# A change to a kernel

A Trainium2 kernel in raw Bass. Each change is traced through the code before it is run; then its result is given, and at the end why.

## The inputs

From the reference program:

~~~python
D_MODEL = 1024
BATCH = 1
SEQ = 256
DEPTH = 1
HEAD_DIM = 64
A_GROUPS = 4
A_WIDTH = A_GROUPS * HEAD_DIM
CHUNK = 128
B_HEADS = 6
B_WIDTH = B_HEADS * HEAD_DIM
DIL_PAIRS = ((128, 1), (512, 4), (2048, 16))
C_HEADS_PER_GROUP = 2
C_GROUPS = len(DIL_PAIRS)
C_HEADS = C_GROUPS * C_HEADS_PER_GROUP
C_WIDTH = C_HEADS * HEAD_DIM
C_DILATIONS = tuple(d for (w, d) in DIL_PAIRS for _ in range(C_HEADS_PER_GROUP))
N_OFFSETS = DIL_PAIRS[0][0] // DIL_PAIRS[0][1] + 1
MIX_WIDTH = A_WIDTH + B_WIDTH + C_WIDTH
IN_WIDTH = 2 * A_WIDTH + 3 * B_WIDTH + 3 * C_WIDTH
Q_BLOCK = 128
D_FF = 2816
CONV_WIDTH = 3
ROPE_THETA = 10000.0
EPS = 1e-6
N_MOD = 6
DEPTH_2 = 2
GRID_W = 64
N_HEADS = 16
N_KV_HEADS = 4
HEAD_DIM_2 = D_MODEL // N_HEADS
GROUP = N_HEADS // N_KV_HEADS
ATTN_QKV = N_HEADS * HEAD_DIM_2 + 2 * N_KV_HEADS * HEAD_DIM_2
GLA_HEADS = 4
GLA_DK = D_MODEL // 2 // GLA_HEADS
GLA_DV = D_MODEL // GLA_HEADS
GLA_QK = GLA_HEADS * GLA_DK
GLA_V = GLA_HEADS * GLA_DV
def setup_inputs(seed=0):
    out = dict(first_inputs(seed))
    for name, value in second_inputs(seed + 1).items():
        if name != "x":
            out[name + "_2"] = value
    return out
def setup_inputs(seed=0):
    import zlib
    import numpy as np
    out = dict(_drawn_inputs(seed))
    spreads = {}
    factors = {'g_sgu': 3.627,
     'conv_b': 2.971,
     'attn_q_norm_2': 8.0,
     'attn_k_norm_2': 6.744,
     'gla_b_gate_2': 3.091,
     'gla_out_norm_2': 3.114}
    for name, (base, spread) in spreads.items():
        noise = np.random.default_rng([zlib.crc32(name.encode()), seed]).standard_normal(out[name].shape)
        drawn = base * np.exp(spread * noise) if base else spread * noise
        out[name] = __import__('jax').numpy.asarray(drawn.astype(out[name].dtype))
    for name, factor in factors.items():
        out[name] = (out[name] * factor).astype(out[name].dtype)
    return out
~~~

## The kernel

This version passes the check below. Parts that the changes do not touch are left out, as marked.

~~~python
from contextlib import ExitStack
import numpy as np
import concourse.bass as bass
from concourse import mybir
ALU = mybir.AluOpType
ACT = mybir.ActivationFunctionType
AX = mybir.AxisListType
F32 = mybir.dt.float32
F32R = mybir.dt.float32r
P = 128
D = 1024
S = 256
KT = D // P
# ... lines 14 to 20 left out
CHUNK = KT * S
RAW_SLOTS = 4
SPLIT_SLOTS = 3
# ... lines 24 to 33 left out
FIRST_CHUNKS = 4
# ... lines 35 to 50 left out
ROWS = [
# ... lines 52 to 87 left out
    out["after"], out["twice"] = np.tile(k > q, (1, TT)), np.tile(1.0 + (k == q), (1, TT))
    out["scan_fwd"] = np.broadcast_to(t % P != 0, (P, S))
    out["scan_bwd"] = np.broadcast_to(t % P != P - 1, (P, S))
    inv = (f(10000.0) ** (-np.arange(0, HD, 2, dtype=f) / f(HD))).astype(f)
    out["inv_freq"] = (np.where(r % 32 < 16, -1.0, 1.0) * inv[16 * (r % 64 // 32) + r % 16])[:, None]
    out["eps"] = np.full((P, 1), EPS)
    out["one"] = np.ones((P, 1))
    return np.ascontiguousarray(np.concatenate([np.asarray(out[n], f) for n in CONST_W], 1))
def weight_stream():
# ... lines 97 to 103 stand in the diff
        s += [("out", n)] + [ada.pop(0) for _ in range(ADA_BESIDE_OUT[n])]
    s += [("gate", 0), ("val", 0)] + ada
    for i in range(1, FF_STEPS + 1):
        s += [("gate", i), ("val", i)] if i < FF_STEPS else []
        s += [("down", i - 1)]
    s += [("qkv", n) for n in range(6)]
    s += [("wo", n) for n in range(4)]
    for layer in range(2):
        if layer == 1:
            s += [("gla", n) for n in range(13)]
# ... lines 114 to 118 left out
STREAM = weight_stream()
LOAD_OF = {key: n for n, key in enumerate(STREAM)}
SPLITS = [key for key in STREAM if key[0] != "ada"]
SPLIT_OF = {key: n for n, key in enumerate(SPLITS)}
def schedule():
    ada = [("ada", p, q) for p in range(2, 6) for q in range(4)]
# ... lines 125 to 141 stand in the diff
                  ("win_c", 4), ("win_c", 5), ("win_d", 1), ("split", 1, 3), ("stick_c", 2), ("mod", 3),
                  ("win_d", 2), ("split", 1, 4), ("split", 1, 5), ("split", 1, 6), ("split", 1, 7)]}
    for n in range(FIRST_CHUNKS, 11):
        s.append(("in", n))
        s += [ada.pop(0) for _ in range(ADA_BESIDE[n])]
        s += extra.get(n, [])
    s.append(("gains", 1))
    for n in range(4):
        s += [("mod", 4)] if n == 3 else []
        s += [("project", "out", n)] + [ada.pop(0) for _ in range(ADA_BESIDE_OUT[n])]
    s += [("gains", 2), ("ada", 5, 0), ("root", 1), ("quarters", 1), ("ada", 5, 1), ("total", 1), ("ada", 5, 2),
          ("scaled", 1), ("ada", 5, 3)]
    for i in range(FF_STEPS + 1):
        s += [("ff_up", i)] if i < FF_STEPS else []
        s += [("mod", 5), ("gains", 3)] if i == 1 else []
# ... lines 157 to 172 left out
    for layer in range(2):
        i = 4 + 2 * layer
        if layer == 1:
            s += [("unscaled", 5)] + [("squares", 5, n) for n in range(4)]
            s += [("gla", 0), ("gla", 1, 0), ("quarters", 5), ("gla", 1, 1), ("total", 5)]
            s += [("gla_in", 0), ("gla_in", 1), ("gla", 2), ("gla_in", 2), ("logits", 0), ("gla", 3), ("gate", 0),
                  ("gla_in", 3), ("gla", 4), ("gate", 1), ("gla_in", 4), ("logits", 1), ("gla", 5),
                  ("keys", 0), ("r_cols", 5), ("gate", 2), ("gla_in", 5)]
            s += [("gla", 6), ("keys", 1), ("gate", 3), ("gla_in", 6), ("gla", 7), ("keys", 2), ("mix", 0),
                  ("gla_in", 7), ("keys", 3), ("gla", 8), ("mix", 1), ("gla_in", 8), ("gla", 9), ("gla_in", 9), ("mixed", 0),
                  ("mix", 2), ("mixed", 1), ("gla", 10), ("gla_in", 10), ("head_sum", 0), ("head_sum", 1),
                  ("head_root", 0), ("head_root", 1), ("mixed", 2), ("mix", 3), ("head_norm", 0), ("head_norm", 1)]
            s += [("silu", j) for j in range(4)] + [("gla", 11), ("gla_in", 11), ("mixed", 3), ("silu", 4), ("silu", 5)]
            s += [("head_gate", j) for j in range(4)] + [("split", 7, k) for k in range(4)]
            s += [("gla", 12), ("gla_in", 12), ("silu", 6), ("silu", 7), ("head_sum", 2), ("head_sum", 3),
# ... lines 188 to 190 left out
        s += [("unscaled", i)] + [("squares", i, n) for n in range(4)] + [("mlp_up", layer, 0), ("quarters", i)]
        s += [("mlp_up", layer, 1, 0), ("total", i), ("mlp_act", layer, 0), ("mlp_up", layer, 1, 1)]
        for n in range(1, MLP_STEPS + 1):
            s += [("mlp_up", layer, n)] if 1 < n < MLP_STEPS else []
# ... lines 195 to 204 left out
LAST_USE = {0: ("in", 10), 1: ("out", 3), 2: ("val", FF_STEPS - 1), 3: ("qkv", 5), 4: ("wo", 3),
            5: ("mlp_in", 0, MLP_STEPS - 1), 6: ("gla", 12), 7: ("gla_out", 3), 8: ("mlp_in", 1, MLP_STEPS - 1)}
FIRST_USE = {("out", 0), ("gate", 0), ("qkv", 0), ("mlp_in", 0, 0), ("mlp_in", 1, 0)}
USES = {"in": 0, "out": 1, "gate": 2, "val": 2, "qkv": 3, "gla": 6}
def build(nc, a, out, known):
    marks, banks, counts, sems = {}, {}, {}, {}
    ctx = ExitStack()
    with ctx:
# ... lines 213 to 218 left out
        def mark(name, *event, by=1):
            counts[name] = counts.get(name, 0) + by
            assert (name, *event) not in marks, (name, event)
            marks[(name, *event)] = (name, counts[name])
            return sem(name), by
# ... lines 224 to 226 left out
        def at(*event):
            name, value = (event[0], 1) if known is None else known[0][event]
            return sem(name), value
        raw = sb("raw", [P, RAW_SLOTS, CHUNK])
        w_hi = sb("w_hi", [P, SPLIT_SLOTS, CHUNK], F32R)
        w_lo = sb("w_lo", [P, SPLIT_SLOTS, CHUNK], F32R)
        const = sb("const", [P, CONST_COLS])
        rows = sb("rows", [P, len(ROWS), P])
        cols = sb("cols", [P, N_COLS])
        mod = sb("mod", [P, 48])
        gain = sb("gain", [P, 4, KT])
        c_rep = sb("c_rep", [P, KT, 32])
        ada = sb("ada", [P, 2, D])
# ... lines 240 to 247 left out
        arena = sb("arena", [P, 48 * S])
# ... lines 249 to 269 left out
        def evacuated(*job):
            name = "act_read" if known is not None and ("act_read", *job) in known[0] else "dve_read"
# ... lines 272 to 286 left out
        def bank(*job):
            return psum[0 if known is None else known[1][job]]
        u_t, v_tok, v_nrm = area(0, 2), area(2, 2), area(4, 2)
        bq_t, bk_t = area(6, 3), area(12, 3)
        vals = arena[:, 15 * S:21 * S].rearrange("p (t c) -> p t c", t=TT)
        cqk, cq_t, ck_t = area(21, 6), area(27, 3), area(33, 3)
        w_sp_r = arena[:, 0:2 * S].rearrange("p (g s) -> p g s", g=4)
        w_sp_t = arena[:, 46 * S:48 * S].rearrange("p (g s) -> p g s", g=4)
        angle = area(38, 6)
        b_sp_b = arena[:, 45 * S:46 * S].rearrange("p (m s) -> p m s", m=2)
        def tiles(idx, k):
            return (a_hi[:, k, :], a_lo[:, k, :]) if idx == 7 and k < 4 else (h_hi[:, k, :], h_lo[:, k, :])
        def stick(h):
            if h < 4:
                return arena[:, 21 * S + h * SP3:21 * S + (h + 1) * SP3]
            return work[:, 6 * (h - 4):6 * (h - 4) + 2, :].rearrange("p n s -> p (n s)")[:, 0:SP3]
        def win_p(h):
            return arena[:, 36 * S + h * SP3:36 * S + (h + 1) * SP3]
        def win_pt(h):
            return arena[:, 27 * S + h * SP3:27 * S + (h + 1) * SP3]
# ... lines 307 to 314 left out
        gv = arena[:, 14 * S:22 * S].rearrange("p (t c) -> p t c", t=TT)
# ... lines 316 to 319 left out
        g_last = ada[:, 1, :]
        w_gate = ada[:, 0, :].rearrange("p (n e) -> p n e", n=2)
        x_rows = work[:, :, :].rearrange("p n s -> p (n s)").rearrange("p (t c) -> p t c", t=TT)
        y_rows = raw[:, 0:2, 0:D]
# ... lines 324 to 326 left out
        def pair_small(t, first):
            o = 16 * (t % 2) + 4 * first
            return small[:, o:o + 4]
        def wview(buf, slot, kt):
            return buf[:, slot, :].rearrange("p (k c) -> p k c", k=kt)
        def chunk(buf, slot, key):
            if key == ("gla", 0):
                return wview(buf, slot, KT)[:, :, 0:P].rearrange("p k (g c) -> p k g c", g=4)
            return buf[:, slot, :]
        def chunk_raw(slot, key):
            if key == ("gla", 0):
                return wview(raw, slot, KT)[:, :, 0:32].rearrange("p k (g c) -> p k g c", g=1).broadcast_to([P, KT, 4, 32])
            return raw[:, slot, :]
        QK = 2 * 3 * S
        def banded(buf, slot):
            return buf[:, slot, 0:QK].rearrange("p (n g h i) -> p n g h i", g=2, h=2, i=16)
        def banded_raw(slot):
            return raw[:, slot, 0:QK].rearrange("p (n h g i) -> p n g h i", g=2, h=2, i=16)
# ... lines 345 to 350 stand in the diff
        @block.sync
        def _(sp):
            def column_chunk(w, c0, n=S):
                return w[:, c0:c0 + n].rearrange("(k p) c -> p k c", p=P)
            def row_chunk(w, r0):
                return w[r0:r0 + S, :].rearrange("(k p) c -> p k c", p=P)
            def sources(key):
                kind, n = key[0], key[-1]
                if kind == "ada" and key[1] < 2:
                    return [(0, column_chunk(a["w_ada"][0], key[1] * D + n * S))], KT
                if kind == "ada":
                    return [(0, row_chunk(a["w_ada"][0][:, key[1] * D:(key[1] + 1) * D], n * S))], 2
                if kind == "in":
                    c0 = IN_COLS[n]
                    if isinstance(c0, tuple):
                        return [(j * P, column_chunk(a["w_in"][0], c, P)) for j, c in enumerate(c0)], KT
                    return [(0, column_chunk(a["w_in"][0], c0))], KT
                if kind == "gla" and n == 0:
                    return [(0, column_chunk(a["gla_w_in_2"][0], GLA_IN - 32, 32))], KT
# ... lines 370 to 375 left out
                if kind == "qkv":
                    w = a["attn_w_qkv_2"][0]
                    if n == K_CHUNK or n == V_CHUNK:
                        return [(0, column_chunk(w, D + n * S))], KT
                    c0 = 2 * S * ((n - 2) // 2) + P * ((n - 2) % 2)
                    return [(P * j + HD * e, column_chunk(w, c0 + S * e + HD * j, HD)) for j in range(2) for e in range(2)], KT
                w, c0 = {
                    "out": lambda: (a["w_out"][0], n * S), "gate": lambda: (a["w_up"][0], n * S),
                    "val": lambda: (a["w_up"][0], D_FF + n * S),
                    "gla": lambda: (a["gla_w_in_2"][0], GLA[n] * S),
                    "mlp_in": lambda: (a["mlp_w_in_2"][key[1]], n * S),
                }[kind]()
                return [(0, column_chunk(w, c0))], KT
            def load_rows(j):
                at_row = 0
                for name, n in ROWS[j].items():
                    if name in ("q_norm", "k_norm"):
                        g = a[f"attn_{name}_2"]
                        for e in range(2):
                            sp.dma_start(rows[at_row:at_row + 1, j, e * HD:(e + 1) * HD], g)\
                                .then_inc(*mark(f"rows{j}_landed", name, e, by=16))
                    else:
                        if name == "b_gate":
                            v = a["gla_b_gate_2"][0]
                        elif name.startswith("conv_w"):
                            v = a["conv_w"][0, int(name[-1]):int(name[-1]) + 1]
                        else:
                            v = a[{"norm_mix": "norm_mix_2", "norm_mlp": "norm_mlp_2",
                                   "out_norm": "gla_out_norm_2"}.get(name, name)]
                        v = v.rearrange("(n p) -> n p", p=P) if len(v.shape) == 1 else \
                            v.rearrange("o (n p) -> (o n) p", p=P)
                        sp.dma_start(rows[at_row:at_row + n, j, :], v)\
                            .then_inc(*mark(f"rows{j}_landed", name, by=16))
                    at_row += n
            def load_const(part):
                o, n = CONST_PARTS[part]
                sp.dma_start(const[:, o:o + n], a["const"][:, o:o + n]).then_inc(*mark(f"{part}_landed", 0, by=16))
            def load_positions():
# ... lines 414 to 425 stand in the diff
                       LOAD_OF[("gate", 4)]: lambda: load_const("late_const")}
            load_rows(0)
            load_const("const")
            for n, key in enumerate(STREAM):
                if n in between:
                    between[n]()
                if n >= RAW_SLOTS:
                    old = STREAM[n - RAW_SLOTS]
                    if old[0] == "ada":
                        sp.wait_ge(*at("ada_added", *old[1:]))
                    else:
                        sp.wait_ge(*at("w_lo", SPLIT_OF[old]))
                slot = n % RAW_SLOTS
                if key[0] == "rows_in":
                    for j, (c0, cols_n, o) in enumerate(((IN_COLS[0], 3 * S, 0), (IN_COLS[FIRST_CHUNKS - 1], S, QK))):
                        dst = raw[:, slot, o:o + 2 * cols_n].rearrange("p (k c) -> p k c", k=2)
                        event = (n,) if j else (n, "part", j)
                        sp.dma_start(dst, row_chunk(a["w_in"][0][:, c0:c0 + cols_n], key[1] * S))\
                            .then_inc(*mark(f"raw_landed{slot}", *event, by=16))
                    continue
                if key[0] == "wo":
                    t, c0 = key[1] // 2, 512 * (key[1] % 2)
                    w = a["attn_w_o_2"][0][:, c0:c0 + 512].rearrange("(t e j p) c -> t e p j c", t=2, e=2, j=4)
                    for e in range(2):
                        event = (n,) if e else (n, "part", e)
                        sp.dma_start(wview(raw, slot, 4)[HD * e:HD * e + HD, :, :], w[t, e])\
                            .then_inc(*mark(f"raw_landed{slot}", *event, by=16))
                    continue
                parts, kt = sources(key)
                for j, (c0, src) in enumerate(parts):
                    dst = wview(raw, slot, kt)[:, :, c0:c0 + src.shape[2]]
                    event = (n,) if j == len(parts) - 1 else (n, "part", j)
                    sp.dma_start(dst, src).then_inc(*mark(f"raw_landed{slot}", *event, by=16))
            for t in range(TT):
                sp.wait_ge(*at("y_right", t))
                sp.dma_start(out[0, t * P:(t + 1) * P, 512:D], y_rows[:, t, 512:D])\
                    .then_inc(*mark("out_landed", t, by=16))
            sp.wait_ge(*at("out_landed", TT - 1))
            sp.wait_ge(*at("out_left_landed", TT - 1))
        @block.scalar
        def _(act):
            done = {"hi": 0}
            def weights_upto(n):
                while done["hi"] <= min(n, len(SPLITS) - 1):
                    m = done["hi"]
                    r = LOAD_OF[SPLITS[m]]
                    act.wait_ge(*landed(r))
# ... lines 473 to 481 stand in the diff
                        act.activation(chunk(w_hi, m % SPLIT_SLOTS, SPLITS[m]), chunk_raw(r % RAW_SLOTS, SPLITS[m]),
                                       ACT.Copy).then_inc(*mark("w_hi", m))
                    done["hi"] += 1
            def ahead(key):
                weights_upto(SPLIT_OF[key] + SPLIT_SLOTS - 1)
            def high(idx, k, src, func=ACT.Copy, **kw):
# ... lines 488 to 491 left out
                elif idx == 7 or idx == 8:
                    if k == 4 and idx == 7:
                        act.wait_ge(*at("chunk_used", SPLIT_OF[LAST_USE[6]]))
                    if k in (4, 6) and idx == 8:
                        act.wait_ge(*at("chunk_used", SPLIT_OF[("gla_out", k // 2)]))
                elif k == 0 and idx > 0:
                    act.wait_ge(*at("chunk_used", SPLIT_OF[LAST_USE[idx - 1]]))
                act.activation(tiles(idx, k)[0], src, func, **kw).then_inc(*mark("high", idx, k))
# ... lines 500 to 510 left out
            def quarters(i):
                act.wait_ge(*at("job", "quarter", i))
                n = 2 if i == 2 else 1
                act.activation(work[:, 0:n, :].rearrange("p n s -> p (n s)"), bank("quarter", i)[:, 0:n * S], ACT.Copy)\
                    .then_inc(*mark("act_read", "quarter", i))
            def sums():
                act.wait_ge(*at("job", "sum", 2))
                act.activation(rstd[:, :], bank("sum", 2)[:, 0:S], ACT.Ln, scale=1.0 / (32 * D), bias=cst("eps"))\
# ... lines 519 to 522 left out
                act.activation(spare[:, 0, :], spare[:, 1, :], ACT.Ln, scale=1.0 / (32 * D), bias=cst("eps"))\
# ... lines 524 to 527 left out
            def total(i):
                act.wait_ge(*at("job", "sum", i))
                act.activation(rstd[:, :], bank("sum", i)[:, 0:S], ACT.Ln, scale=1.0 / (32 * D), bias=cst("eps"))\
# ... lines 531 to 533 left out
            def copy(job, dst, func=ACT.Copy, **kw):
                act.wait_ge(*at("job", *job))
                act.activation(dst, bank(*job)[:, 0:S], func, **kw).then_inc(*mark("act_read", *job))
            def setup():
                act.dma_start(x_rows, a["x"][0].rearrange("(t p) c -> p t c", p=P)).then_inc(*mark("x_landed", 0, by=16))
# ... lines 539 to 542 left out
            def ada_sums(p, q):
                if q == 3:
                    act.wait_ge(*at("ada_added", p, 3))
                    if p > 1:
                        act.wait_ge(*(at("job", "mod", p - 2, 3) if p < 4 else at("job", "mod", p - 2)))
                    act.activation(ada[:, p % 2, 0:512], bank("ada", p)[:, :], ACT.Copy).then_inc(*mark("act_read", "ada", p))
            def part(p, q):
                act.wait_ge(*at("ada_added", p, q))
                act.activation(ada[:, p, q * S:q * S + S], bank("ada", p, q)[:, 0:S], ACT.Copy)\
                    .then_inc(*mark("act_read", "ada", p, q))
            def turn_x():
                for j in range(0, 4, 2):
                    act.wait_ge(*at("job", "x", j))
                    act.activation(x_t[:, 2 * j:2 * j + 2, :], bank("x", j)[:, :].rearrange("p (k s) -> p k s", k=2),
                                   ACT.Copy).then_inc(*mark("act_read", "x", j))
# ... lines 558 to 571 left out
            def first(q):
                act.wait_ge(*at("dve_read", "mod", 0, q))
                for k in (2 * q, 2 * q + 1):
                    act.wait_ge(*at("normed", 0, k))
                    high(0, k, y_t[:, k, :], ACT.Identity, bias=mod[:, k:k + 1])
            def scaled(i):
                for k in range(KT):
                    act.wait_ge(*at("normed", i, k))
                    high(SET_OF_NORM[i], k, y_t[:, k, :], ACT.Identity, bias=mod[:, 24 * i + k:24 * i + k + 1])
            def evict(n):
                act.wait_ge(*at("job", "in", n, 1))
                for m in range(2):
                    t = 2 * n + m
                    dst, scale = (cqk[:, t, :], 0.125 if t < 3 else 1.0) if n < 3 else (bq_t[:, t - 6, :], 0.125)
                    act.activation(dst, first_sum(n, m), ACT.Copy, scale=scale).then_inc(*mark("act_read", "in", n, m))
            def take_in(n):
                for m in range(2):
                    job = ("in", n, m)
                    t = 2 * n + m
                    if n == IN_U:
                        act.wait_ge(*at("job", "w_sp", 0))
# ... lines 593 to 613 left out
            def stick_a(h):
# ... lines 615 to 623 left out
            def win_a(h):
# ... lines 625 to 634 left out
            def win_c(h):
                act.wait_ge(*at("job", "win_t", h))
                act.activation(win_pt(h), bank("win_t", h)[:, 0:SP3], ACT.Copy).then_inc(*mark("act_read", "win_t", h))
            def project(kind, n):
                ahead((kind, n))
            def ff_up(i):
                if i == 1:
                    act.wait_ge(*at("ada_added", 5, 3))
# ... lines 643 to 665 left out
                for f in range(2):
                    act.wait_ge(*at("ff_product", i, f))
                    if i >= 2 and f == 0:
                        act.wait_ge(*at("chunk_used", SPLIT_OF[("down", i - 2)]))
# ... lines 670 to 732 left out
            def mlp_up(layer, i, m=0):
                if m == 0:
                    ahead(("mlp_in", layer, i))
                if (layer, i) == (0, 2):
                    act.wait_ge(*at("w_gate_zero", 0))
                    for h in range(4):
                        for j in range(2):
                            r = 32 * h + 16 * j
                            act.dma_start(w_gate[r:r + 16, j, h * P:h * P + P],
                                          a["gla_w_gate_up_2"][0, j][:, h * P:h * P + P])\
                                .then_inc(*mark("w_gate_landed", h, j, by=16))
                    act.dma_start(g_last, a["final_norm_2"].rearrange("(o n) -> o n", o=1).broadcast_to([P, D]))\
                        .then_inc(*mark("g_last_landed", 0, by=16))
            def mlp_act(layer, i):
                for f in range(2):
                    act.wait_ge(*at("dve_read", "mlp_in", layer, i, f))
                    if i >= 2 and f == 0:
                        act.wait_ge(*at("chunk_used", SPLIT_OF[("mlp_out", layer, i - 2)]))
                    act.activation(a_hi[:, 2 * (i % 2) + f, :], ff_g[:, f, :], ACT.Square)\
                        .then_inc(*mark("hidden_hi", "mlp_out", layer, i, f))
            def gla(n, m=0):
# ... lines 754 to 760 left out
            def silu(j):
                act.wait_ge(*at("dve_read", "gla", 9 + j // 2, j % 2))
# ... lines 763 to 780 left out
            def mix(h):
# ... lines 782 to 784 left out
                act.activation(pair[:, h % 2, :, :], bank("pair_fwd", h)[:, :].rearrange("p (t s) -> p t s", t=TT),
                               ACT.Copy).then_inc(*mark("act_read", "pair_fwd", h))
# ... lines 787 to 801 left out
            def down_rows(i):
                ahead(("mlp_out", 1, i))
            def finish():
                act.wait_ge(*at("w_lo", len(SPLITS) - 1))
                for t in range(TT):
# ... lines 807 to 814 left out
                    act.activation(small[:, 70 + t:71 + t], small[:, 66 + t:67 + t], ACT.Ln, scale=1.0 / D,
# ... lines 816 to 824 left out
                    act.dma_start(out[0, t * P:(t + 1) * P, 0:512], y_rows[:, t, 0:512])\
                        .then_inc(*mark("out_left_landed", t, by=16))
            steps = {"setup": setup, "ada": ada_sums, "turn_x": turn_x, "sines": sines, "root": root, "round": round_first, "part": part, "evict": evict, "first": first, "scaled": scaled,
                     "split": split, "silu": silu, "unscaled": unscaled,
                     "squares": squares, "quarters": quarters, "total": total, "in": take_in, "v_norm": v_norm,
                     "stick_a": stick_a, "stick_b": stick_b, "win_a": win_a, "win_b": win_b, "win_c": win_c,
                     "project": project, "heads_out": heads_out, "ff_up": ff_up, "down": down, "qkv": qkv, "q_a": q_a,
                     "sums": sums, "k_a": k_a, "k_b": k_b, "values": values, "q_scale": q_scale, "att_exps": att_exps, "att_b": att_b,
                     "att_y": att_y, "mlp_up": mlp_up, "mlp_act": mlp_act, "gla": gla, "gla_in": gla_in, "gate": gate, "mix": mix,
# ... lines 834 to 838 left out
        def _(dve):
            done = {"lo": 0}
            def weights_lo_upto(n):
                while done["lo"] <= min(n, len(SPLITS) - 1):
                    m = done["lo"]
                    key = SPLITS[m]
                    r = LOAD_OF[key]
                    dve.wait_ge(*landed(r))
                    dve.wait_ge(*at("w_hi", m))
                    if key[0] == "rows_in":
                        low, full, high = banded(w_lo, m % SPLIT_SLOTS), banded_raw(r % RAW_SLOTS), banded(w_hi, m % SPLIT_SLOTS)
                        for h in range(2):
                            dve.tensor_tensor(low[:, :, :, h, :], full[:, :, :, h, :], high[:, :, :, h, :].bitcast(F32),
                                              ALU.subtract).then_inc(*mark("w_lo_banded", m, h))
                        dve.tensor_tensor(w_lo[:, m % SPLIT_SLOTS, QK:CHUNK], raw[:, r % RAW_SLOTS, QK:CHUNK],
                                          w_hi[:, m % SPLIT_SLOTS, QK:CHUNK].bitcast(F32), ALU.subtract).then_inc(*mark("w_lo", m))
                    else:
                        dve.tensor_tensor(chunk(w_lo, m % SPLIT_SLOTS, key), chunk_raw(r % RAW_SLOTS, key),
                                          chunk(w_hi, m % SPLIT_SLOTS, key).bitcast(F32), ALU.subtract)\
                            .then_inc(*mark("w_lo", m))
                    done["lo"] += 1
# ... lines 860 to 866 stand in the diff
                ahead(("mlp_out", 1, i))
            def qkv(n, m=0):
                if n == 0:
                    dve.wait_ge(*at("late_const_landed", 0))
                if m == (1 if n == 3 else 0):
                    ahead(("qkv", n))
            def gla(n, m=0):
                if m == 0:
                    ahead(("gla", n))
            def mlp_up(layer, i, m=0):
                if m == 0:
                    ahead(("mlp_in", layer, i))
# ... lines 879 to 902 left out
            def heads_out(q, half):
                if half == 0:
                    ahead(("wo", q))
# ... lines 906 to 914 left out
            def columns(j):
                dve.wait_ge(*at("job", "rows", j))
                o = COL_AT[next(iter(ROWS[j]))]
                n = sum(ROWS[j].values())
                dve.tensor_copy(cols[:, o:o + n], bank("rows", j)[:, 0:n]).then_inc(*mark("dve_read", "rows", j))
                same(("cols", j), ("dve_read", "rows", j))
            def setup():
                columns(0)
            def turn_x():
# ... lines 924 to 929 left out
            def angles():
# ... lines 931 to 941 left out
                for j, part in enumerate(TWO_PI):
                    dve.wait_ge(*at("reduce", 3 + j))
                    dve.scalar_tensor_tensor(out=angle[:, 4, :], in0=angle[:, 5, :], scalar=-part,
# ... lines 945 to 954 left out
            def mask_w_sp():
                dve.wait_ge(*at("more_const_landed", 0))
                for g in range(4):
                    dve.wait_ge(*at("job", "w_sp", 0))
                    dve.tensor_tensor(w_sp_t[:, g, :], bank("w_sp", 0)[:, g * P:(g + 1) * P], cst("upto"), ALU.mult)\
                        .then_inc(*(mark("dve_read", "w_sp", 0) if g == 3 else mark("w_sp_masked", g)))
            def modulation(p, q=None):
                if q is not None:
                    dve.wait_ge(*at("job", "mod", p, q))
                    o = KT * p + 2 * q
                    groups = bank("mod", p, q)[:, 0:S:32].rearrange("p (b g) -> p b g", g=4)
                    dve.tensor_reduce(mod[:, o:o + 2], groups, AX.X, ALU.add).then_inc(*mark("mod_summed", p, q))
                    dve.wait_ge(*at("mod_summed", p, q))
                    dve.wait_ge(*at("cols", 1))
                    dve.tensor_tensor(mod[:, o:o + 2], mod[:, o:o + 2], col("b_ada", o, 2), ALU.add)\
                        .then_inc(*mark("dve_read", "mod", p, q))
                    return
                dve.wait_ge(*at("job", "mod", p))
                sums = mod[:, KT * p:KT * p + KT].rearrange("p (h b) -> p b h", h=2)
                bias = col("b_ada", KT * p, KT).rearrange("p (h b) -> p b h", h=2)
                groups = bank("mod", p)[:, 0:512:32].rearrange("p (b k h) -> p b h k", k=2, h=2)
                dve.tensor_reduce(sums, groups, AX.X, ALU.add).then_inc(*mark("mod_summed", p))
                dve.wait_ge(*at("mod_summed", p))
                dve.tensor_tensor(sums, sums, bias, ALU.add).then_inc(*mark("dve_read", "mod", p))
            def gains(n, q=0):
                if n == 0:
                    dve.wait_ge(*at("dve_read", "mod", 1, q))
                    k = slice(2 * q, 2 * q + 2)
                    dve.scalar_tensor_tensor(out=gain[:, 0, k], in0=mod[:, KT + 2 * q:KT + 2 * q + 2], scalar=1.0,
                                             in1=col("g_mix", 2 * q, 2), op0=ALU.add, op1=ALU.mult)\
                        .then_inc(*mark("gains", 0, q))
                elif n == 1:
                    dve.wait_ge(*at("dve_read", "mod", 2))
                    dve.tensor_scalar(gain[:, 2, :], mod[:, 16:24], 1.0, None, ALU.add).then_inc(*mark("gains", 1))
                elif n == 2:
                    dve.wait_ge(*at("dve_read", "mod", 4))
                    dve.scalar_tensor_tensor(out=gain[:, 1, :], in0=mod[:, 32:40], scalar=1.0,
                                             in1=col("g_ffn", 0, KT), op0=ALU.add, op1=ALU.mult)\
                        .then_inc(*mark("gains", 2))
                else:
                    dve.wait_ge(*at("dve_read", "mod", 5))
                    dve.tensor_scalar(gain[:, 3, :], mod[:, 40:48], 1.0, None, ALU.add).then_inc(*mark("gains", 3))
                    dve.wait_ge(*at("gains", 3))
            def normed(i, k):
                dve.scalar_tensor_tensor(out=y_t[:, k, :], in0=x_t[:, k, :], scalar=gain[:, i, k:k + 1],
                                         in1=rstd[:, :], op0=ALU.mult, op1=ALU.mult).then_inc(*mark("normed", i, k))
            def quarter_normed(i, q):
                dve.wait_ge(*at("rstd", i))
# ... lines 1003 to 1009 stand in the diff
                dve.scalar_tensor_tensor(out=h_lo[:, k, :], in0=y_t[:, k, :], scalar=mod[:, 24 * i + k:24 * i + k + 1],
                                         in1=h_hi[:, k, :].bitcast(F32), op0=ALU.add, op1=ALU.subtract)\
                    .then_inc(*mark("low", SET_OF_NORM[i], k))
            def first(q):
                for k in (2 * q, 2 * q + 1):
                    low_of_scaled(0, k)
            def scaled(i):
                dve.wait_ge(*at("rstd", i))
                dve.wait_ge(*at("gains", 2 * i))
                for k in range(KT + 1):
                    if k < KT:
                        normed(i, k)
                    if k > 0:
                        low_of_scaled(i, k - 1)
            def rope(n):
# ... lines 1025 to 1054 left out
            def gate_mix():
# ... lines 1056 to 1072 left out
            def stick_a(h):
# ... lines 1074 to 1086 left out
            def win_a(h):
# ... lines 1088 to 1128 left out
            def project(kind, n):
                i = NEXT_NORM[kind]
                ahead((kind, n), 2 if n >= 2 else 1)
                for m in range(2):
                    k = 2 * n + m
                    dve.wait_ge(*at("job", kind, n, m))
                    if kind == "out":
                        if k == 0:
                            dve.wait_ge(*at("gains", 1))
# ... lines 1138 to 1175 left out
            def mlp_act(layer, i):
                if (layer, i) == (0, 1):
                    dve.memset(ada[:, 0, :], 0.0).then_inc(*mark("w_gate_zero", 0))
# ... lines 1179 to 1215 left out
            def turn(dst, src, *event):
# ... lines 1217 to 1222 left out
                dve.stream_shuffle(swapped, src, SWAPPED).then_inc(*mark("turn_swapped", *event))
                dve.tensor_tensor(own, src, both("axial_cos"), ALU.mult).then_inc(*mark("turn_cos", *event))
# ... lines 1225 to 1330 left out
            def keys(h):
                dve.wait_ge(*at("decay", h, 1))
                dve.wait_ge(*at("dve_read", "gla", 4, 1))
# ... lines 1334 to 1373 left out
            def finish():
                dve.wait_ge(*at("g_last_landed", 0))
                for t in range(TT):
                    for half in range(2):
                        r = slice(512 * half, 512 * half + 512)
                        dve.wait_ge(*at("last_square", t, half))
                        if half == 0:
                            dve.tensor_scalar(small[:, 68 + t:69 + t], small[:, 64 + t:65 + t], 1.0 / D, EPS, ALU.mult, ALU.add)\
                                .then_inc(*mark("last_bias", t))
                        dve.tensor_tensor(weighted[:, t, r], sum_rows(t, half)[:, :], g_last[:, r], ALU.mult)\
                            .then_inc(*mark("weighted", t, half))
                    dve.wait_ge(*at("weighted", t, 1))
                    dve.wait_ge(*at("last_rstd", t))
# ... lines 1387 to 1393 stand in the diff
                     "project": project, "ff_up": ff_up, "mlp_act": mlp_act, "add_down": add_down, "q_b": q_b, "q_turn": q_turn,
                     "k_a": k_a, "k_b": k_b, "k_c": k_c, "att_a": att_a, "att_scale": att_scale,
                     "att_y": att_y, "gla_in": gla_in, "gate": gate, "keys": keys, "mix": mix,
                     "mixed": mixed, "head_norm": head_norm, "head_gate": head_gate, "down_rows": down_rows, "finish": finish}
            for step in schedule():
                if step[0] in steps:
                    steps[step[0]](*step[1:])
        @block.tensor
        def _(pe):
            seen = set()
            def operand(idx, k):
                if (idx, k) not in seen:
                    seen.add((idx, k))
                    pe.wait_ge(*at("low", idx, k))
# ... lines 1408 to 1413 stand in the diff
            def used(key, event):
                same(("chunk_used", SPLIT_OF[key]), event)
            def high_by_both(dst, high, both, start):
                pe.matmul(dst, high, both[0], start=start, stop=False, skip_group_check=True)
                return pe.matmul(dst, high, both[1], start=False, stop=False, skip_group_check=True)
            def both_by_high(dst, both, high, start):
# ... lines 1420 to 1423 left out
            def feature_tile(idx, key, m, midway=None):
                slot = weights(key)
                dst = take(pe, *key, m)[:, 0:S]
                for k in range(KT):
                    operand(idx, k)
                    high_by_both(dst, wview(w_hi, slot, KT)[:, k, m * P:m * P + P], (h_hi[:, k, :], h_lo[:, k, :]), k == 0)
                if midway is not None:
                    midway()
                low_weights(key)
                for k in range(KT):
                    ins = crossed(dst, wview(w_lo, slot, KT)[:, k, m * P:m * P + P], h_hi[:, k, :], k == KT - 1)
                ins.then_inc(*mark("job", *key, m))
            def token_tile(idx, key, t):
# ... lines 1437 to 1439 left out
                for k in range(KT):
                    operand(idx, k)
                    both_by_high(dst, (h_hi[:, k, rows_t], h_lo[:, k, rows_t]), wview(w_hi, slot, KT)[:, k, :], k == 0)
                low_weights(key)
                for k in range(KT):
                    ins = crossed(dst, h_hi[:, k, rows_t], wview(w_lo, slot, KT)[:, k, :], k == KT - 1)
                ins.then_inc(*mark("job", *key, t))
            def project_chunk(idx, key, tile=feature_tile, n=2):
                if key in FIRST_USE and tile is feature_tile and n == 2:
                    slot = weights(key)
                    dst = [take(pe, *key, m)[:, 0:S] for m in range(n)]
                    for k in range(KT):
                        operand(idx, k)
                        for m in range(n):
                            high_by_both(dst[m], wview(w_hi, slot, KT)[:, k, m * P:m * P + P],
                                         (h_hi[:, k, :], h_lo[:, k, :]), k == 0)
                    low_weights(key)
                    for m in range(n):
                        for k in range(KT):
                            ins = crossed(dst[m], wview(w_lo, slot, KT)[:, k, m * P:m * P + P], h_hi[:, k, :], k == KT - 1)
# ... lines 1460 to 1464 left out
            def turn_rows(j):
                n = sum(ROWS[j].values())
                last = list(ROWS[j])[-1]
                pe.wait_ge(*(at(f"rows{j}_landed", last, 1) if last == "k_norm" else at(f"rows{j}_landed", last)))
                pe.transpose(take(pe, "rows", j)[:, 0:n], rows[0:n, j, :], cst("ident")[0:n, 0:n])\
                    .then_inc(*mark("job", "rows", j))
# ... lines 1471 to 1473 left out
            def turn_x():
# ... lines 1475 to 1483 left out
            def turn_w_sp():
                pe.wait_ge(*at("w_sp_landed", 0))
                dst = take(pe, "w_sp", 0)
                for g in range(4):
                    ins = pe.transpose(dst[:, g * P:(g + 1) * P], w_sp_r[:, g, :], cst("ident"))
                ins.then_inc(*mark("job", "w_sp", 0))
            def ada_step(p, q):
                r = LOAD_OF[("ada", p, q)]
                dst = psum[ADA_BANK]
                if q == 0:
                    if ADA_BANK in ring["last"]:
                        pe.wait_ge(*evacuated(*ring["last"][ADA_BANK]))
                    ring["last"][ADA_BANK] = ("ada", p)
                    banks[("ada", p)] = ADA_BANK
                pe.wait_ge(*landed(r))
                src = wview(raw, r % RAW_SLOTS, 2)
                for kk in range(2):
                    for half in range(2):
                        g = 32 * (2 * kk + half)
                        ins = pe.matmul(dst[g:g + 32, :], c_rep[:, 2 * q + kk, :], src[:, kk, 512 * half:512 * half + 512],
# ... lines 1504 to 1510 stand in the diff
                else:
# ... lines 1512 to 1519 stand in the diff
                                        stop=(j == 1), skip_group_check=True)
                ins.then_inc(*mark("ada_added", p, q))
            def modulation(p, q=None):
                job = ("mod", p) if q is None else ("mod", p, q)
                pe.wait_ge(*at("act_read", "ada", *job[1:]))
                dst = take(pe, *job)
                first, n = (0, 4) if q is None else (q * S, 2)
# ... lines 1527 to 1538 stand in the diff
                        ring["last"][n] = ("in", n, 1)
                    for m in range(2):
                        high_by_both(first_sum(n, m), row_tile(w_hi, slot, j, n, m), (h_hi[:, k, :], h_lo[:, k, :]),
                                     k == 0 and m == 0)
            def rows_low(q, half):
                key = ("rows_in", q)
# ... lines 1545 to 1553 left out
                if half == 1:
                    if q < 3:
                        ins.then_inc(*mark("added", *key))
                    else:
                        ring["set"] = range(FIRST_CHUNKS - 1, ADA_BANK)
                    used(key, ("added", *key) if q < 3 else ("job", "in", FIRST_CHUNKS - 1, 1))
            def take_in(n):
                project_chunk(0, ("in", n), token_tile if n >= IN_V else feature_tile)
            def gate_mix():
                pe.wait_ge(*at("v_normed", 0))
                pe.wait_ge(*at("dve_read", "w_sp", 0))
# ... lines 1565 to 1572 left out
            def stick_a(h):
# ... lines 1574 to 1607 left out
            def win_a(h):
# ... lines 1609 to 1659 left out
            def mlp_up(layer, i, m=None):
# ... lines 1661 to 1756 left out
            def heads_out(q, half):
# ... lines 1758 to 1761 left out
                def high_part(o):
                    b = 4 + o // 2
                    first = q < 2 and half == 0 and o % 2 == 0
# ... lines 1765 to 1836 left out
            def r_cols(i):
                pe.wait_ge(*(at("rstd_both", 3) if i == 3 else at("rstd", i)))
                dst, src = take(pe, "r_cols", i), (rstd_x if i == 3 else rstd)
# ... lines 1840 to 1886 left out
            def gla(n, m=None):
# ... lines 1888 to 1890 left out
                    feature_tile(6, ("gla", n), m)
# ... lines 1892 to 1894 left out
                    project_chunk(6, ("gla", n), token_tile if 5 <= n < 9 else feature_tile)
            def logits(pair_of):
                if pair_of == 0:
                    pe.wait_ge(*at("w_gate_landed", 3, 1))
                    pe.wait_ge(*at("dve_read", "gla", 0, 0))
# ... lines 1900 to 1920 left out
            def mixed(h):
                pe.wait_ge(*at("paired", h))
                pe.wait_ge(*at("act_read", "gla", 8, 1))
# ... lines 1924 to 1968 left out
~~~

## The check

Each version is built for the chip and then run in the instruction-level simulator with its race detector on. The run must end, and the outputs must be finite and agree with the reference within bounds. A version can fail by a data race, a semaphore race, a deadlock, NaN or inf, wrong values, a read of memory that it has not written, or a refusal by the build. The simulator fills memory that was never written with NaN and refuses most reads of bytes that still belong to an earlier tile.

## Change 1, to the kernel above

~~~diff
--- before.py
+++ after.py
@@ -97,7 +97,7 @@
     ada = [("ada", p, q) for p in range(2, 6) for q in range(4)]
     s = []
     for q in range(4):
-        s += [("ada", 1, q), ("ada", 0, q), ("rows_in", q)]
+        s += [("ada", p, q) for p in (1, 0) if q < 2] + [("rows_in", q)]
     for n in range(FIRST_CHUNKS, 11):
         s += [("in", n)] + [ada.pop(0) for _ in range(ADA_BESIDE[n])]
     for n in range(4):
@@ -125,17 +125,17 @@
     s = [("setup",), ("turn_x",), ("root", 0), ("part", 1, 0), ("quarters", 0), ("rows", 1), ("mod", 1, 0), ("gains", 0, 0),
          ("total", 0), ("part", 0, 0), ("normed", 0, 0), ("mod", 0, 0), ("round", 0), ("first", 0), ("round_low", 0)]
     for q in range(1, 4):
-        s += [("part", 1, q), ("rows_high", q - 1, 0), ("part", 0, q), ("rows_high", q - 1, 1), ("mod", 1, q), ("gains", 0, q),
-              ("normed", 0, q), ("mod", 0, q), ("round", q), ("first", q), ("rows_low", q - 1, 0), ("rows_low", q - 1, 1),
+        s += [("part", 1, q), ("rows_high", q - 1, 0), ("part", 0, q), ("mod", 1, q), ("gains", 0, q), ("normed", 0, q),
+              ("rows_high", q - 1, 1, 0), ("mod", 0, q), ("rows_high", q - 1, 1, 1), ("round", q), ("first", q), ("rows_low", q - 1, 0), ("rows_low", q - 1, 1),
               ("round_low", q)]
         s += {1: [("angles",)], 2: [("sines",)], 3: [("round", 4), ("round_low", 4)]}[q]
     s += [("rows_high", 3, 0), ("rows_high", 3, 1), ("rows_low", 3, 0), ("rows_low", 3, 1),
           ("evict", 0), ("evict", 1), ("rope", 0), ("round", 5), ("evict", 2), ("evict", 3)]
-    extra = {4: [("rope", 1), ("rope", 2), ("w_sp",)],
-             5: [("rows", 2), ("rows", 3), ("rows", 4), ("win_a", 0), ("win_a", 1)],
+    extra = {4: [("rope", 1), ("rope", 2), ("w_sp",), ("rows", 2), ("rows", 3), ("rows", 4)],
+             5: [("win_a", 0), ("win_a", 1)],
              6: [("win_a", 2), ("win_a", 3), ("stick_a", 0), ("stick_a", 1)],
              7: [("win_a", 4), ("win_a", 5), ("v_norm",), ("stick_b", 0), ("stick_b", 1)],
-             8: [("gate_mix",), ("mod", 2), ("stick_a", 2), ("stick_a", 3)],
+             8: [("gate_mix",), ("mod", 2), ("low_in", 9), ("stick_a", 2), ("stick_a", 3)],
              9: [("stick_a", 4), ("stick_b", 2), ("win_b",), ("stick_b", 3), ("stick_a", 5)],
              10: [("stick_b", 4), ("stick_b", 5), ("win_c", 0), ("win_c", 1), ("split", 1, 0), ("split", 1, 1),
                   ("stick_c", 0), ("win_c", 2), ("win_c", 3), ("win_d", 0), ("stick_c", 1), ("split", 1, 2),
@@ -345,6 +345,9 @@
         def row_tile(buf, slot, j, n, m):
             o = j * 3 * S + n * S + m * P if n < 3 else QK + j * S + m * P
             return buf[:, slot, o:o + P]
+        def early_home(p, q):
+            o = 8 * (2 * (q - 2) + 1 - p) * S
+            return arena[:, o:o + CHUNK].rearrange("p (k c) -> p k c", k=KT)
         def landed(n):
             return at(f"raw_landed{n % RAW_SLOTS}", n)
         block = ctx.enter_context(nc.Block())
@@ -414,12 +417,18 @@
                 sp.dma_start(pos_i[:, :], a["positions"].broadcast_to([P, S])).then_inc(*mark("pos_landed", 0, by=16))
             def load_mixers():
                 load_const("more_const")
+                sp.wait_ge(*at("ada_added", 1, 2))
                 sp.dma_start(w_sp_r, a["w_sp"][0].rearrange("g t s -> t g s")).then_inc(*mark("w_sp_landed", 0, by=16))
             def load_b_sp():
                 for g in range(4):
                     sp.dma_start(b_sp_b[64 * (g % 2):64 * (g % 2) + 64, g // 2, :],
                                  a["b_sp"][0, g:g + 1, :].broadcast_to([64, P])).then_inc(*mark("b_sp_landed", g, by=16))
-            between = {LOAD_OF[("ada", 0, 0)]: lambda: load_rows(1), LOAD_OF[("rows_in", 0)]: load_positions,
+            def load_early(q):
+                for p in (1, 0):
+                    sp.dma_start(early_home(p, q), column_chunk(a["w_ada"][0], p * D + q * S))\
+                        .then_inc(*mark("early_landed", p, q, by=16))
+            between = {LOAD_OF[("rows_in", 2)]: lambda: load_early(2), LOAD_OF[("rows_in", 3)]: lambda: load_early(3),
+                       LOAD_OF[("ada", 0, 0)]: lambda: load_rows(1), LOAD_OF[("ada", 0, 1)]: load_positions,
                        LOAD_OF[("in", 4)] + 1: load_mixers, LOAD_OF[("in", 5)]: lambda: load_rows(2),
                        LOAD_OF[("in", 5)] + 1: lambda: load_rows(3), LOAD_OF[("in", 5)] + 2: lambda: load_rows(4),
                        LOAD_OF[("in", 6)] + 1: load_b_sp,
@@ -473,9 +482,8 @@
                     if m >= SPLIT_SLOTS:
                         act.wait_ge(*at("chunk_used", m - SPLIT_SLOTS))
                     if SPLITS[m][0] == "rows_in":
-                        for h in range(2):
-                            act.activation(banded(w_hi, m % SPLIT_SLOTS)[:, :, :, h, :],
-                                           banded_raw(r % RAW_SLOTS)[:, :, :, h, :], ACT.Copy).then_inc(*mark("w_hi_banded", m, h))
+                        act.activation(banded(w_hi, m % SPLIT_SLOTS)[:, :, :, 0, :],
+                                       banded_raw(r % RAW_SLOTS)[:, :, :, 0, :], ACT.Copy).then_inc(*mark("w_hi_banded", m))
                         act.activation(w_hi[:, m % SPLIT_SLOTS, QK:CHUNK], raw[:, r % RAW_SLOTS, QK:CHUNK], ACT.Copy)\
                             .then_inc(*mark("w_hi", m))
                     else:
@@ -860,7 +868,10 @@
             def ahead(key, n=1):
                 weights_lo_upto(SPLIT_OF[key] + n)
             def take_in(n):
-                ahead(("in", n))
+                if n != 8:
+                    ahead(("in", n))
+            def low_in(n):
+                weights_lo_upto(SPLIT_OF[("in", n)])
             def down(*key):
                 ahead(key)
             def down_rows(i):
@@ -1003,7 +1014,16 @@
                 dve.wait_ge(*at("gains", i, q))
                 for k in (2 * q, 2 * q + 1):
                     normed(i, k)
+            def round_half(q):
+                r, m = LOAD_OF[("rows_in", q)], SPLIT_OF[("rows_in", q)]
+                dve.wait_ge(*landed(r))
+                if m >= SPLIT_SLOTS:
+                    dve.wait_ge(*at("chunk_used", m - SPLIT_SLOTS))
+                dve.tensor_copy(banded(w_hi, m % SPLIT_SLOTS)[:, :, :, 1, :], banded_raw(r % RAW_SLOTS)[:, :, :, 1, :])\
+                    .then_inc(*mark("w_hi_half", m))
             def round_low(n):
+                if n < FIRST_CHUNKS:
+                    dve.wait_ge(*at("w_hi_half", n))
                 weights_lo_upto(n)
             def low_of_scaled(i, k):
                 dve.wait_ge(*at("high", SET_OF_NORM[i], k))
@@ -1387,7 +1407,7 @@
                     dve.tensor_scalar(y_rows[:, t, 512:D], weighted[:, t, 512:D], small[:, 72 + t:73 + t], None, ALU.mult)\
                         .then_inc(*mark("y_right", t))
             steps = {"setup": setup, "rows": columns, "angles": angles, "w_sp": mask_w_sp, "in": take_in, "down": down, "qkv": qkv,
-                     "gla": gla, "mlp_up": mlp_up, "mod": modulation, "gains": gains, "normed": quarter_normed, "turn_x": turn_x, "round_low": round_low, "first": first, "scaled": scaled, "rope": rope,
+                     "gla": gla, "mlp_up": mlp_up, "mod": modulation, "gains": gains, "normed": quarter_normed, "turn_x": turn_x, "round": lambda n: round_half(n) if n < FIRST_CHUNKS else None, "round_low": round_low, "low_in": low_in, "first": first, "scaled": scaled, "rope": rope,
                      "v_norm": v_norm, "gate_mix": gate_mix, "stick_a": stick_a, "stick_b": stick_b,
                      "stick_c": stick_c, "win_a": win_a, "win_b": win_b, "win_d": win_d, "split": split,
                      "unscaled": unscaled, "sums": sums, "r_cols": r_cols, "rescale": rescale, "heads_out": heads_out,
@@ -1408,6 +1428,8 @@
             def weights(key):
                 n = SPLIT_OF[key]
                 pe.wait_ge(*at("w_hi", n))
+                if key[0] == "rows_in":
+                    pe.wait_ge(*at("w_hi_half", n))
                 return n % SPLIT_SLOTS
             def low_weights(key):
                 pe.wait_ge(*at("w_lo", SPLIT_OF[key]))
@@ -1504,7 +1526,7 @@
                                         start=(q == 0), stop=(q == 3), skip_group_check=True)
                 ins.then_inc(*mark("ada_added", p, q))
             def part(p, q):
-                r = LOAD_OF[("ada", p, q)]
+                r = None if q >= 2 else LOAD_OF[("ada", p, q)]
                 dst = psum[ADA_BANK]
                 if ADA_BANK in ring["last"]:
                     pe.wait_ge(*evacuated(*ring["last"][ADA_BANK]))
@@ -1512,8 +1534,8 @@
                     pe.wait_ge(*at("c_act", 0))
                 ring["last"][ADA_BANK] = ("ada", p, q)
                 banks[("ada", p, q)] = ADA_BANK
-                pe.wait_ge(*landed(r))
-                src = wview(raw, r % RAW_SLOTS, KT)
+                pe.wait_ge(*(at("early_landed", p, q) if q >= 2 else landed(r)))
+                src = early_home(p, q) if q >= 2 else wview(raw, r % RAW_SLOTS, KT)
                 for j in range(2):
                     for g in range(4):
                         ins = pe.matmul(dst[32 * g:32 * g + 32, 0:S], c_rep[:, 4 * j + g, :], src[:, 4 * j + g, :], start=(j == 0),
@@ -1527,12 +1549,12 @@
                 for b in range(n):
                     ins = pe.transpose(dst[:, b * P:(b + 1) * P], ada[:, p % 2, first + b * P:first + (b + 1) * P], cst("ident"))
                 ins.then_inc(*mark("job", *job))
-            def rows_high(q, j):
+            def rows_high(q, j, half=None):
                 slot, k = weights(("rows_in", q)), 2 * q + j
                 if k == 0:
                     ring["set"] = range(FIRST_CHUNKS, ADA_BANK)
                 operand(0, k)
-                for n in range(FIRST_CHUNKS):
+                for n in range(FIRST_CHUNKS) if half is None else (2 * half, 2 * half + 1):
                     if k == 0:
                         if n in ring["last"]:
                             pe.wait_ge(*evacuated(*ring["last"][n]))
~~~

### Trace

1. Hunks in order.
 - `weight_stream` drops the ada chunks with p in (1, 0) and q in (2, 3).
 - `schedule` reorders the quarter loop, splits `rows_high(q-1, 1)` into halves, moves ("rows", 2..4) to extra 4 and adds ("low_in", 9).
 - `early_home` places four chunks in `arena`.
 - Sync: `load_mixers` gains a wait; `load_early` adds four DMAs on semaphore `early_landed`; `load_positions` moves.
 - Scalar rounds only band half 0.
 - Vector gets `low_in`, `round_half` (semaphore `w_hi_half`), a wait in `round_low` and table entries.
 - Tensor: `weights` waits for `w_hi_half`; `part` reads `early_home`; `rows_high` takes `half`.

2. Stream indices by hand. q=0 gives ada(1,0)=0, ada(0,0)=1, rows_in0=2. q=1 gives ada(1,1)=3, ada(0,1)=4, rows_in1=5. Then rows_in2=6, rows_in3=7, in4=8. With `RAW_SLOTS = 4`, load 4 waits ada_added(1,0), load 5 ada_added(0,0), load 6 w_lo of split 0, load 7 ada_added(1,1), load 8 ada_added(0,1), load 9 w_lo of split 1. Each of these is produced by steps placed before the step that needs the load. No key lookup for ada(1,2) remains: `r = None if q >= 2 else LOAD_OF[...]`. `load_early(2)` runs before load 6 and `load_early(3)` before load 7, and neither waits for anything of its own.

3. Arena addresses: (1,2) at 0, (0,2) at 8S, (1,3) at 16S, (0,3) at 24S, each 8S long, ending at 32S of 48S. `angle` is area(38, 6), clear of them. Is anything in 0..32S written while PE still reads? `w_sp_r` (0..2S) is loaded only after `sp.wait_ge(*at("ada_added", 1, 2))`, and that event is marked on the last matmul of `part(1, 2)`. `evict` writes `cqk` (21S..27S) and `bq_t` (6S..9S) after ("job", "in", n, 1), whose matmuls PE issues after `part(0, 3)`. The Trainium skill's TensorE page says MATMULs start and complete in program order, so the read is over. The rope and `u_t` writes come later still. No printed earlier writer touches this range; some areas are left out.

4. Does PE see the right bytes at `part(1, 2)`? The writers are
 `for p in (1, 0): sp.dma_start(early_home(p, q), ...).then_inc(*mark("early_landed", p, q, by=16))`.
 `mark` counts by name only: `counts[name] = counts.get(name, 0) + by`. So (1,2) has value 16, (0,2) 32, (1,3) 48, (0,3) 64, all on one semaphore. PE waits `at("early_landed", p, q)`: at least 16 for (1,2), 32 for (0,2), 48 for (1,3), 64 for (0,3).
 The first two DMAs are issued back to back on Sync with no wait between. The third and fourth follow after load 6's wait for w_lo(0), which is no wait for either early DMA.

5. Can the wait for 16 be met by another increment? The skill's DMA page states that completion is not FIFO per issuing engine, and that two in-flight DMAs sharing one semaphore let a wait for the first pass before it has landed; it asks for one semaphore per in-flight slot. Here the +1 writes of (0,2) count towards 16 just as those of (1,2) do. Eight engines of each can make 16 with half of (1,2) missing. Nothing orders (1,2) before (0,2): no DMA waits for the other, and PE is the only waiter on these events in the printed lines, apart from the indirect ada_added.
 Likewise 32 can be met partly by (1,3), since `load_early(3)` may be issued before `part(0, 2)` passes. Only the wait for 64 is exact.

6. Is the same shape harmless elsewhere because of how waits are chosen? The `rows{j}_landed` waits name the last part, so the total is required. `raw_landed{slot}` has one semaphore per slot, and reuse of a slot waits for its consumer. `w_gate_landed` is waited at (3, 1), the last one. `early_landed` is thus a wait at an intermediate count with later DMAs in flight. This stands as a fault.

7. `round_half`. SPLITS excludes ada, so rows_in q is split q. For q=3, m=3 uses slot 0 and waits `chunk_used` 0, which `rows_low(0, 1)` supplies at loop trip q=1. The copy reads `raw` after `landed(r)`; `w_lo` is waited before the raw slot is reloaded, and comes later on the same engine. Half 1 of `w_hi` is written by Vector, half 0 and the tail by Scalar, so the columns are disjoint. Readers: `weights` waits both `w_hi` and `w_hi_half`; `weights_lo_upto` follows `round_low`'s wait on `w_hi_half`. The operands are SBUF on both sides with three free dims, the shape the banded subtract already used; w_lo shows Vector writing F32R. Order per trip is ("round", q), ("first", q), ("round_low", q), so the event is marked first. For 4 and 5 the lambda does nothing on Vector and Scalar still rounds.

8. Reordered quarter loop, middle trip q=2. PE: part(1,2), rows_high(1,0), part(0,2) waiting act_read of ada(1,2), mod(1,2), rows_high(1,1,0) on banks 0 and 1, mod(0,2), rows_high(1,1,1) on banks 2 and 3, then the two rows_low. Scalar runs part(1,2), part(0,2), round, first, in that order; Vector runs mod 1, gains, normed, mod 0, round, first, round_low. Each wait looks back along these lists, so no cycle appears. Only k == 0 sets `ring["set"]`, with j=0 and half None. Both halves cover n = 0..3 once.

9. ("rows", 2..4) in extra 4. Sync issues `load_rows(4)` at in5+2, having loaded up to in5+1. With a ada chunks beside in4, in5 = 9+a, and load in5+1 = 10+a waits for old index 6+a, which lies at or before the last ada beside in4. All of those are consumed before extra 4 (in4's low split by `("round_low", 4)`). So the transposes can get their rows.

10. `low_in(9)`. `take_in(8)` skips splitting in9, and `low_in` does it after gate_mix and mod 2. Split in8 was done by `take_in(7)`. Whether an earlier load waits for w_lo of in9 depends on `ADA_BESIDE`, left out; mod 2 itself needs only ada(2, *), which the schedule should consume by step 8. No cycle can be shown from the printed lines.

11. Weighing. The one fault established is step 5: `early_landed` at 16, 32 and 48 may be met by increments of different DMAs. It is present on every schedule as an unordered relation, and is met at `part(1, 2)`, early in the run. A detector would report it as an ambiguous wait; the stale arena read behind it is the secondary form. The low_in order is only a possible stall. Forecast: the version should fail with a semaphore race on `early_landed`.

Verdict before the run: it fails with a semaphore race (chance of passing: 14 in 100).

### Result

The version failed with a semaphore race.

~~~text
SemaphoreRace: PE (I-4426) waits for semaphore $109 early_landed >= 16, which can be met by SP (I-70) (incremented it to 16) and also by SP (I-76) (incremented it to 64): on hardware the wait may pass after either.
~~~

## Trying a fix

Step 5 of the trace found this. `PE (I-4426)` is the wait at 16 in `part(1, 2)`; `SP (I-70)` is the load of (1, 2), and `SP (I-76)`, whose increment reached 64, is the load of (0, 3). Each load needs its own semaphore.

~~~diff
--- before.py
+++ after.py
@@ -427,5 +427,5 @@
                 for p in (1, 0):
                     sp.dma_start(early_home(p, q), column_chunk(a["w_ada"][0], p * D + q * S))\
-                        .then_inc(*mark("early_landed", p, q, by=16))
+                        .then_inc(*mark(f"early_landed{p}{q}", p, q, by=16))
             between = {LOAD_OF[("rows_in", 2)]: lambda: load_early(2), LOAD_OF[("rows_in", 3)]: lambda: load_early(3),
                        LOAD_OF[("ada", 0, 0)]: lambda: load_rows(1), LOAD_OF[("ada", 0, 1)]: load_positions,
@@ -1535,5 +1535,5 @@
                 ring["last"][ADA_BANK] = ("ada", p, q)
                 banks[("ada", p, q)] = ADA_BANK
-                pe.wait_ge(*(at("early_landed", p, q) if q >= 2 else landed(r)))
+                pe.wait_ge(*(at(f"early_landed{p}{q}", p, q) if q >= 2 else landed(r)))
                 src = early_home(p, q) if q >= 2 else wview(raw, r % RAW_SLOTS, KT)
                 for j in range(2):
~~~

Each early load now has a semaphore that only it increments, so a wait for 16 means that all of that load has landed. The patch takes three more semaphores, likely within what the build can give. The order of waits is unchanged, so no deadlock is added. What remains is a second fault in left-out arena writers, or around `low_in`, hidden by the first. A pass is likelier than not. Chance of passing: 77 in 100.

The patched version passed the check.

The pass bears out the shared semaphore as the fault, and shows that the build takes three more semaphores and that no second fault was hidden, as far as the simulator sees. It settles nothing about a chip. The patch cures the fault and keeps the early loads. "Each load needs its own semaphore" is too strong: one semaphore per quarter, with both waits at its full 32, would also be sound.

## Why change 1 failed

The deciding rule is on the Trainium skill's DMA page: a DMA's completion increments come from engines that finish independently, so with two DMAs in flight on one semaphore, a count short of the full total names neither. Before the change, `part` waited on `landed(r)`, with one semaphore per raw slot and a slot reloaded only after its consumer. A run on a chip could read stale bytes: the page reports stale reads measured on trn2 in this pattern.

The trace in hindsight. The forecast of a semaphore race was right, and steps 4 and 5 decided it. The message's 16 and 64 agree with the first and last of the counts in step 4. Step 10 rested on `ADA_BESIDE`, whose values are left out; step 9 counts with a free a and does not need them. The patched version leaves `low_in` as it was and passed, so the possible stall of step 10 did not occur in the simulator.

To carry over. When several DMAs move to one new semaphore and are each waited for by an intermediate count, check that something orders each completion before the next DMA's increments; issue order on the queue does not.
